# A change to a kernel

A Trainium2 kernel in Tile. Each change is traced through the code before it is run; then its result is given, and at the end why.

## The inputs

From the reference program:

~~~python
D_MODEL = 1024
BATCH = 1
SEQ = 256
DEPTH = 2
CHUNK = 64
MEM_LEN = 256
Q_BLOCK = 128
RMS_EPS = 1e-6
NEG_INF = -1e30
FOX_HEAD_DIM = 64
FOX_HEADS = (D_MODEL // 2) // FOX_HEAD_DIM
DIFF_QK_DIM = 64
DIFF_V_DIM = 2 * DIFF_QK_DIM
DIFF_HEADS = (D_MODEL // 2) // DIFF_V_DIM
ATTN_IN_WIDTH = 3 * FOX_HEADS * FOX_HEAD_DIM + FOX_HEADS + DIFF_HEADS * (4 * DIFF_QK_DIM + DIFF_V_DIM)
MLSTM_HEADS = 4
MLSTM_V_DIM = D_MODEL // MLSTM_HEADS
MLSTM_QK_DIM = MLSTM_V_DIM // 2
MLSTM_CONV = 4
MLSTM_IN_WIDTH = 2 * MLSTM_HEADS * MLSTM_QK_DIM + 2 * MLSTM_HEADS * MLSTM_V_DIM + 2 * MLSTM_HEADS
XATTN_HEADS = 4
XATTN_HEAD_DIM = D_MODEL // XATTN_HEADS
D_FF = 256 * math.ceil(8 * D_MODEL / 3 / 256)
FFN_CONV = 3
N_EVEN = (DEPTH + 1) // 2
N_ODD = DEPTH // 2
GRID_W = 64
CTX_LEN = 256
ROPE_BASE = 10000.0
EPS = 1e-6
MLA_HEADS = 8
MLA_NOPE = 64
MLA_ROPE = 32
MLA_QK = MLA_NOPE + MLA_ROPE
MLA_V = 64
MLA_Q_RANK = 384
MLA_KV_RANK = 256
GQA_HEADS = 8
GQA_KV_HEADS = 2
def setup_inputs(seed=0):
    out = dict(first_inputs(seed))
    for name, value in second_inputs(seed + 1).items():
        if name != "x":
            out[name + "_2"] = value
    return out
def setup_inputs(seed=0):
    import zlib
    import numpy as np
    out = dict(_drawn_inputs(seed))
    spreads = {}
    factors = {'mix_norm': 2.738,
     'xattn_norm': 8.0,
     'mem_norm': 8.0,
     'ffn_norm': 3.289,
     'diff_lk1': 8.0,
     'diff_lq2': 8.0,
     'diff_subln': 5.982,
     'mlstm_b_i': 64.0,
     'mlstm_head_norm': 8.0,
     'ffn_conv_b': 3.367,
     'final_norm': 2.994,
     'ctx_2': 3.317,
     'b_mod_2': 4.074,
     'g_norm1_2': 8.0,
     'g_norm2_2': 6.572,
     'g_cq_2': 8.0,
     'g_ckv_2': 8.0,
     'g_qn_mla_2': 8.0,
     'g_kn_mla_2': 8.0,
     'g_qn_gqa_2': 8.0,
     'g_kn_gqa_2': 8.0,
     'conv_b_2': 8.0}
    for name, (base, spread) in spreads.items():
        noise = np.random.default_rng([zlib.crc32(name.encode()), seed]).standard_normal(out[name].shape)
        drawn = base * np.exp(spread * noise) if base else spread * noise
        out[name] = __import__('jax').numpy.asarray(drawn.astype(out[name].dtype))
    for name, factor in factors.items():
        out[name] = (out[name] * factor).astype(out[name].dtype)
    return out
~~~

## The kernel

This version passes the check below. Parts that the changes do not touch are left out, as marked.

~~~python
import math
from contextlib import ExitStack
from itertools import islice
import concourse.bass as bass
import concourse.tile as tile
from concourse import mybir
F32 = mybir.dt.float32
F32R = mybir.dt.float32r
AF = mybir.ActivationFunctionType
ALU = mybir.AluOpType
AX = mybir.AxisListType
PSUM = bass.MemoryType.PSUM
P = 128
D = 1024
T = 256
FF = 2816
NF = FF // P
NEG = -1e30
EPS = 1e-6
SLOTS, RAWS, SPLITS = 25, 5, 4
ORDER = "NbbbbGQbbKBGVbVVVVOQbOOOQAAAA", "NGQBGKVVQOFOVQVVOAAAOA"
JOB = "at", "at", "mm", "ao"
MERGE = "10F2", "210"
FILL = (1, 0, 0, 0, 0), (4, 0, 0, 1, 0), 0, (5, 0, 0, 0, 0), (5, 1, 0, 1, 0)
BANKS = {"mm": 2, "acc": 2, "at": 2, "tp": 1, "ao": 1}
ROLES = {n: (r.split()[0], k) for r, k in {
    "diag": 3, "junk": 1, "ev": 3, "e y2 u": 4, "pt gg y": 3, "th e1 zq yb fg dr": 3, "sq lg gr mr xs": 2,
    "rb": 1, "qg qm km kg krj ra rb gt mh lamj": 4}.items() for n in r.split()}
class Xt:
    def __init__(self, hi, lo):
        self.hi, self.lo = hi, lo
class Net:
    def __init__(self, ctx, tc, a, out, taps=None):
        self.tc, self.nc, self.a, self.out, self.taps = tc, tc.nc, a, out, taps
        self.ctx = ctx
        self.res = self.pool("res", 1)
        self.sp = self.pool("small", 3)
        self.rawp = self.pool("raw", RAWS)
        self.hlp = self.pool("hl", SPLITS)
        self.ap = self.pool("act", SLOTS)
        self.banks = {t: self.pool(t, n, space=PSUM) for t, n in BANKS.items()}
        self.cp = self.pool("const", 1)
# ... lines 43 to 46 left out
    def pool(self, name, bufs, **k):
        return self.ctx.enter_context(self.tc.tile_pool(name=name, bufs=bufs, **k))
    def use(self, a, b):
        self.alias = {"A": a, "B": b}
    def fill(self, n):
        for _ in range(int(n)):
            next(self.spare, None)
    def tick(self, n=1):
        for _ in range(int(n)):
            next(self.side, None)
    def tap(self, name, t):
        if self.taps is not None and name in self.taps:
            self.nc.sync.dma_start(out=self.taps[name], in_=t)
    def slot(self, shape, dt=F32, name="s", tag="s"):
        return self.ap.tile(shape, dt, name=name, tag=tag, bufs=SLOTS if tag == "s" else 8)
    def work(self, shape, name, dt=F32):
        tag, bufs = ROLES[name]
        return self.wp.tile(shape, dt, name=name, tag=tag, bufs=bufs)
    def small(self, n, name):
        return self.sp.tile([P, n], F32, name=name, tag=f"{name}{n}")
    def bank(self, shape, tag="mm"):
        tag = self.alias.get(tag, tag)
        return self.banks[tag].tile(shape, F32, name=tag, tag=tag)
    def load(self, name, shape, pool=None, src=None, tag=None):
        t = (pool or self.cp).tile(shape, F32, name=name, tag=tag or name)
        self.nc.sync.dma_start(out=t, in_=self.a[name] if src is None else src)
        return t
    def stream(self, name, run=0, short=0):
        return Stream(self, self.a[name], run, short)
    def split(self, src, hi, lo):
        self.nc.scalar.copy(out=hi, in_=src)
        self.nc.vector.tensor_sub(out=lo, in0=src, in1=hi.bitcast(F32))
    def mm3(self, ps, whi, wlo, xhi, xlo, first, last):
        m = self.nc.tensor.matmul
        m(ps, whi, xhi, start=first, stop=False)
        m(ps, whi, xlo, start=False, stop=False)
        m(ps, wlo, xhi, start=False, stop=last)
    def mm3t(self, ps, xhi, xlo, whi, wlo, first, last):
        m = self.nc.tensor.matmul
        m(ps, xhi, whi, start=first, stop=False)
        m(ps, xhi, wlo, start=False, stop=False)
        m(ps, xlo, whi, start=False, stop=last)
    def feat(self, ps, st, ft, x, kt=8):
        hi, lo = st.unit(ft * kt // 8)
        o = (ft * kt % 8) * P
        for k in range(kt):
            w = slice(o + k * P, o + k * P + P)
            self.mm3(ps, hi[:, w], lo[:, w], x[k].hi, x[k].lo, k == 0, k == kt - 1)
    def feats(self, ps, st, ft, xs):
        for i, x in enumerate(xs):
            self.feat(ps[:, i * T:i * T + T], st, ft, x)
    def feat2(self, ps, st, ft, x, along):
        if not along:
            for s in range(2):
                self.feat(ps[:, s], st, ft + s, x)
            return
        us = [st.unit(ft), st.unit(ft + 1)]
        for k in range(8):
            w = slice(k * P, k * P + P)
            for s, (hi, lo) in enumerate(us):
                self.mm3(ps[:, s], hi[:, w], lo[:, w], x[k].hi, x[k].lo, k + s == 0, k + s == 8)
    def feat_pairs(self, st, n, x, emit, base=0):
        for j in range(n // 2):
            ps = self.bank([P, 2, T])
            self.feat2(ps, st, base + 2 * j, x, base + j == 0)
            emit(j, ps)
    def tok(self, st, base, x, nt, emit, width=256, per=4, wide=False, tag="acc", last=False):
        if last:
            us = [st.unit(base + i) for i in range((len(x) + per - 1) // per)]
            for t in range(nt):
                ps, s = self.bank([P, 1, width], tag), slice(t * P, t * P + P)
                for k, v in enumerate(x):
                    hi, lo = us[k // per]
                    w = slice((k % per) * width, (k % per) * width + width)
# ... lines 121 to 124 left out
        ps = [self.bank([P, b, width], tag) for _ in range(nt // b)]
        for k, v in enumerate(x):
            hi, lo = st.unit(base + k // per)
            w = slice((k % per) * width, (k % per) * width + width)
# ... lines 129 to 134 left out
    def new_sums(self, name="ss"):
        ss = self.res.tile([P, 2, 5], F32, name=name, tag=name)
        self.nc.gpsimd.memset(ss[:, :, 4], D * EPS)
        return ss
    def sumsq(self, x, ss, c, ts=(0, 1)):
        for t in ts:
            junk = self.work([P, T], "junk", mybir.dt.bfloat16)
            self.nc.scalar.activation(out=junk, in_=x[:, t, T * c:T * c + T], func=AF.Square, accum_out=ss[:, t, c:c + 1])
    def power(self, out, in_):
        n = in_.shape[-1]
        self.nc.gpsimd.tensor_tensor(out=out, in0=in_, in1=self.mhalf[:, :n], op=ALU.pow)
    def new_xt(self, tag="xt"):
        r = []
        for k in range(8):
            t = self.slot([P, 2, T], F32R, tag, tag)
            if tag == "s":
                self.nc.gpsimd.memset(t[:, 0, :1].bitcast(F32), 0.0)
            r.append(Xt(t[:, 0], t[:, 1]))
        return r
    def joint_xt(self):
        return [Xt(self.slot([P, 512], F32R, "xt", "xt"), self.slot([P, 512], F32R, "xc", "xc")) for _ in range(8)]
    def rstd(self, ss):
        v, r = self.small(2, "nv"), self.small(2, "nr")
        self.nc.vector.tensor_reduce(out=v, in_=ss, axis=AX.X, op=ALU.add)
        self.power(r, v)
        return r
    def begin(self, gain=None):
        self.ss, self.ngain = self.new_sums(), gain
        if gain is not None:
            self.nxt = self.new_xt()
    def chunk(self, c, tag="mm", sums=True):
        nc = self.nc
        if self.ngain is not None:
            ps = self.bank([P, 2, T], tag)
            for i in range(2):
                for t in range(2):
                    nc.tensor.transpose(ps[:, i, t * P:t * P + P], self.x[:, t, T * c + P * i:T * c + P * i + P], self.ident)
            for i in range(2):
                f = 2 * c + i
                self.evac(ps[:, i], self.nxt[f], self.ngain[:, f:f + 1])
        if sums:
            self.sumsq(self.x, self.ss, c)
    def scales(self):
        nc = self.nc
        r = self.rstd(self.ss)
        ps = self.bank([P, T], "tp")
        for t in range(2):
            nc.tensor.matmul(ps[:, t * P:t * P + P], self.one.to_broadcast([P, P]), self.diag(r[:, t:t + 1]), start=True, stop=True)
        rb = self.work([P, T], "rb")
        nc.scalar.copy(out=rb, in_=ps)
        return r, rb.unsqueeze(1).to_broadcast([P, 2, T])
    def rstd1(self, ss, t):
        v, r = self.small(1, "nv"), self.small(1, "nr")
        self.nc.vector.tensor_reduce(out=v, in_=ss[:, t], axis=AX.X, op=ALU.add)
        self.power(r, v)
        return r
    def diag(self, r):
        d = self.work([P, P], "diag")
        self.nc.vector.tensor_scalar(out=d, in0=self.ident, scalar1=r, scalar2=None, op0=ALU.mult)
        return d
    def norm(self, x, ss, gain, shift=None, dst=None):
# ... lines 196 to 208 left out
    def evac(self, ps, d, scale=None, shift=None):
        nc = self.nc
        if shift is not None:
            w = self.work([P, ps.shape[-1]], "ev")
            nc.vector.tensor_scalar(out=w, in0=ps, scalar1=scale, scalar2=shift, op0=ALU.mult, op1=ALU.add)
            nc.scalar.copy(out=d.hi, in_=w)
            nc.vector.tensor_sub(out=d.lo, in0=w, in1=d.hi.bitcast(F32))
        elif scale is not None:
            nc.scalar.activation(out=d.hi, in_=ps, func=AF.Identity, scale=scale)
            nc.vector.scalar_tensor_tensor(out=d.lo, in0=ps, scalar=scale, in1=d.hi.bitcast(F32), op0=ALU.mult, op1=ALU.subtract)
        else:
            nc.scalar.copy(out=d.hi, in_=ps)
            nc.vector.tensor_sub(out=d.lo, in0=ps, in1=d.hi.bitcast(F32))
    def setup(self):
        nc, a = self.nc, self.a
        self.x = self.res.tile([P, 2, D], F32, name="x")
        self.ident = self.load("ident", [P, P], self.res)
# ... lines 226 to 228 left out
        self.mhalf = self.res.tile([P, 16], F32, name="mhalf")
        nc.gpsimd.memset(self.mhalf, -0.5)
        nc.vector.tensor_scalar(out=self.gains, in0=self.gains, scalar1=32.0, scalar2=None, op0=ALU.mult)
        self.one = self.res.tile([P, 1], F32, name="one")
# ... lines 233 to 244 left out
    def masks(self):
        self.tri = self.load("tri", [P, 2, T])
        self.mcausal = self.load("mcausal", [P, 384])
        self.mchunk = self.load("mchunk", [P, 384])
    def sums(self, x, name):
        ss = self.new_sums(name)
        for c in range(4):
            self.sumsq(x, ss, c)
        return ss
    def row(self, i, n):
        return self.ident[:n, i:i + 1].to_broadcast([n, P])
    def add_res(self, c, final=True, job=None):
        def f(s, ps):
            d = self.x[:, s:s + 1, T * c:T * c + T] if job else self.x[:, :, T * c:T * c + T]
            self.nc.vector.tensor_add(out=d, in0=ps, in1=d)
            if job:
                self.sumsq(self.x, self.ss, c, (s,))
                job.part(s)
            elif final:
                self.chunk(c)
        return f
# ... lines 266 to 269 left out
        mx, nb, sm = self.small(n, "mx"), self.small(n, "nb"), self.small(n, "sm")
# ... lines 271 to 280 left out
    def log_sigmoid(self, z, n):
        nc = self.nc
        e, lo = self.small(n, "lse"), self.small(n, "lsl")
        nc.scalar.activation(out=e, in_=z, func=AF.Abs)
        nc.scalar.activation(out=e, in_=e, func=AF.Exp, scale=-1.0)
        nc.scalar.activation(out=e, in_=e, func=AF.Ln, bias=1.0)
        nc.vector.scalar_tensor_tensor(out=lo, in0=z, scalar=0.0, in1=e, op0=ALU.min, op1=ALU.subtract)
        return lo
    def first_tok(self, wname, xt, r, bias):
        v, z = self.slot([P, 2, T], name="v"), self.small(16, "z").rearrange("p (t h) -> p t h", t=2)
        def f(t, ps):
            self.nc.vector.scalar_tensor_tensor(out=z[:, t], in0=ps[:, 0, T:], scalar=r[:, t:t + 1], in1=bias, op0=ALU.mult, op1=ALU.add)
            self.nc.scalar.activation(out=v[:, t], in_=ps[:, 0, :T], func=AF.Identity, scale=r[:, t:t + 1])
        self.tok(self.stream(wname), 0, xt, 2, f, width=264, per=2, wide=True)
        return v, z
    def scaled(self, out, ps, r):
        self.nc.scalar.activation(out=out[:, 0], in_=ps[:, 0], func=AF.Identity, scale=r[:, 0:1])
        self.nc.vector.tensor_scalar(out=out[:, 1], in0=ps[:, 1], scalar1=r[:, 1:2], scalar2=None, op0=ALU.mult)
    def mixer0(self, *fill):
# ... lines 300 to 303 left out
        sf, sv = self.stream("w_qk"), self.stream("w_v")
        def vout(c):
            def f(s, ps):
                v[c] = self.slot([P, 2, T], name="v")
                self.scaled(v[c], ps, r)
            return f
        qk = {}
        def qkout(j, ps):
            qk[j] = self.slot([P, 2, T], name="qk")
            nc.vector.tensor_tensor(out=qk[j], in0=ps, in1=rb, op=ALU.mult)
        def group(g):
            for c in (2 * g, 2 * g + 1)[g == 0:]:
                self.tok(sv, 2 * c - 2, xt, 2, vout(c))
            self.feat_pairs(sf, 8, xt, lambda j, ps: qkout(4 * g + j, ps), base=8 * g)
# ... lines 318 to 323 left out
        fneg = self.cp.tile([8, T], F32, name="fneg", tag="row")
        nc.vector.tensor_scalar(out=fneg, in0=fps, scalar1=-8.0, scalar2=None, op0=ALU.mult)
        frow = self.dram.tile([8, T], F32, name="frow", tag="frow")
        nc.sync.dma_start(out=frow, in_=fneg)
        fm = [self.cp.tile([P, 4, 384], F32, name="fm", tag=f"fm{g}") for g in range(2)]
# ... lines 329 to 343 left out
        nlam = self.cp.tile([P, 1], F32, name="nlam")
# ... lines 345 to 349 left out
        def operand():
            t = self.slot([P, 2, T], F32R)
            o.append(Xt(t[:, 0], t[:, 1]))
            return o[-1]
# ... lines 354 to 411 left out
    def project(self, wname, o, fill, job=None):
        st = self.stream(wname)
        self.fill(fill[0])
        for c in range(4):
            last = job is not None and c == 3
            self.tok(st, 2 * c, o, 2, self.add_res(c, job=job if last else None), last=last)
            self.fill(fill[c + 1])
    def mem_setup(self):
        self.mem = self.res.tile([P, 2, D], F32, name="mem", tag="second")
        for t in range(2):
            self.nc.sync.dma_start(out=self.mem[:, t], in_=self.a["mem"][t])
        self.mss = self.sums(self.mem, "mss")
# ... lines 424 to 428 left out
        def kout(j, ps):
            t = self.slot([P, 2, T], name="mk")
            nc.scalar.copy(out=t, in_=ps)
            k.append(t)
        def vout(t, ps):
            s = self.slot([P, 2, T], name="mv")
            nc.vector.tensor_copy(out=s, in_=ps)
            v.append(s)
# ... lines 437 to 454 left out
        def qout(j, ps):
            q[j] = self.slot([P, 2, T], name="xq")
            nc.scalar.copy(out=q[j], in_=ps)
# ... lines 458 to 485 left out
    def ffn1(self, l, fill):
        nc = self.nc
        xt = self.job.done(self.gains[:, 4 * l + 3])
        cw = self.wp.tile([P, 44, 4], F32, name="cw", tag="cw", bufs=1)
# ... lines 490 to 518 left out
    def mixer1(self, *fill):
# ... lines 520 to 530 left out
        bt = self.cp.tile([P, 2, 4], F32, name="bt")
        ct = self.cp.tile([P, 2, 4], F32, name="ct")
# ... lines 533 to 537 left out
        crow = self.cp.tile([4, T], F32, name="crow", tag="row")
# ... lines 539 to 557 left out
        nm, en = (self.cp.tile([P, 4, 2], F32, name=n) for n in ("nm", "en"))
# ... lines 559 to 573 left out
        v, og = [v0], []
        def vout(t, ps):
            s = self.slot([P, 2, T], name="v")
            self.scaled(s, ps, r)
            v.append(s)
        def gout(t, ps):
            s = self.slot([P, 2, T], name="og")
            for i in range(2):
                nc.scalar.activation(out=s[:, i], in_=ps[:, i], func=AF.Tanh, scale=rh[:, i:i + 1])
            nc.vector.tensor_scalar(out=s, in0=s, scalar1=1.0, scalar2=None, op0=ALU.add)
            og.append(s)
# ... lines 585 to 630 left out
    def modulation(self, l):
        nc = self.nc
        if l == 0:
# ... lines 634 to 638 left out
            self.cs = self.res.tile([P, 8, 32], F32, name="cs")
            nc.gpsimd.memset(self.cs, 0.0)
            nc.vector.tensor_scalar(out=self.cs[:, :, :2], in0=th3, scalar1=0.5, scalar2=None, op0=ALU.mult)
        gates = self.dram.tile([2, 2, 2, 512], F32, name="gates", tag=f"gates{l}")
        cols = {part: self.res.tile([P, 2, 8], F32, name="mc", tag=f"mc{l}{part}") for part in (0, 1, 3, 4)}
        return (cols, gates), self.mod_steps(l, cols, gates)
    def mod_steps(self, l, cols, gates):
        nc = self.nc
        for c3 in range(3):
# ... lines 648 to 650 left out
            for k in range(8):
                for half in range(2):
                    raw = self.rawp.tile([P, 2, 512], F32, name="raw", tag="raw")
# ... lines 654 to 679 left out
    def gate_rows(self, gates, i, streams):
        g = {}
        for s in streams:
            for h in range(2):
                g[s, h] = self.work([P, 512], "gt")
                self.nc.sync.dma_start(out=g[s, h], in_=gates[i, h, s].unsqueeze(0).to_broadcast([P, 512]))
        return g
    def ctx_setup(self):
        self.xc = self.res.tile([P, 2, D], F32, name="xc", tag="second")
        for t in range(2):
            self.nc.sync.dma_start(out=self.xc[:, t], in_=self.a["ctx"][t])
        self.ssc = self.sums(self.xc, "ssc")
        self.rope = self.load("rope", [P, 2, 2, 96], tag="mcausal")
    def rope_table(self, t, g):
        nc = self.nc
        n = g.shape[-1]
        w = n // 2
        r = self.rope[:, :, :, 0:32] if n == 32 else self.rope[:, :, :, 32:96]
        bc = lambda v: v.unsqueeze(1).to_broadcast([P, 2, v.shape[-1]])
        nc.vector.tensor_tensor(out=t[:, 0], in0=r[:, 0], in1=bc(g), op=ALU.mult)
        nc.vector.tensor_tensor(out=t[:, 1, :, :w], in0=r[:, 1, :, :w], in1=bc(g[:, w:]), op=ALU.mult)
        nc.vector.tensor_tensor(out=t[:, 1, :, w:], in0=r[:, 1, :, w:], in1=bc(g[:, :w]), op=ALU.mult)
        return t
    def rotate(self, v, tab):
        nc = self.nc
        _, q, m, n = v.shape
        w = n // 2
        a, b = self.work([P, q, m, n], "ra"), self.work([P, q, m, n], "rb")
        bc = lambda u: u.unsqueeze(2).to_broadcast([P, q, m, u.shape[-1]])
        nc.gpsimd.tensor_tensor(out=a, in0=v, in1=bc(tab[:, 0]), op=ALU.mult)
        nc.vector.tensor_tensor(out=b[:, :, :, :w], in0=v[:, :, :, w:], in1=bc(tab[:, 1, :, :w]), op=ALU.mult)
        nc.vector.tensor_tensor(out=b[:, :, :, w:], in0=v[:, :, :, :w], in1=bc(tab[:, 1, :, w:]), op=ALU.mult)
        nc.vector.tensor_tensor(out=v, in0=a, in1=b, op=ALU.add)
    def take(self, out, ps):
        self.nc.scalar.copy(out=out, in_=ps)
    def head_rstd(self, vs, eps, scale=None, extra=None):
        nc = self.nc
        _, q, m, n = vs[0].shape
# ... lines 718 to 730 left out
    def wide(self, w=512):
        if w == T:
            t = self.slot([P, 2, T], F32R, "hl")
            return Xt(t[:, 0], t[:, 1])
        return Xt(self.slot([P, 512], F32R, "wh"), self.slot([P, 512], F32R, "wl"))
    def part(self, xs, s):
        return [Xt(v.hi[:, s * T:s * T + T], v.lo[:, s * T:s * T + T]) for v in xs]
    def heads_t(self, k, gain, tag="s"):
        nc = self.nc
        tp = self.bank([P, 4, P], "B")
        for h in range(4):
            nc.tensor.transpose(tp[:96, h], k[:, h], self.ident)
        d = self.slot([P, 4, P], name="kq", tag=tag)[:96]
        nc.scalar.activation(out=d, in_=tp[:96], func=AF.Identity, scale=gain)
        return d
    def latent(self, n, base, sf, x, gc, eps, name):
# ... lines 747 to 756 left out
        sm = self.bank([P, 2], "B")
# ... lines 758 to 760 left out
        v, r = self.small(2, "lv"), self.cp.tile([P, 2], F32, name=name, tag=name)
# ... lines 762 to 764 left out
    def layer2_start(self, l, mod):
        nc = self.nc
        L = Layer()
        L.l, (L.cols, L.gates) = l, mod
        gb = self.load("g_rows", [P, 320], src=self.a[f"g_rows{l}"], tag="mchunk")
        L.gc = self.load("g_cols", [P, 9], src=self.a[f"g_cols{l}"])
# ... lines 771 to 774 left out
        L.gr = self.cp.tile([P, 2], F32, name="gr", tag="gr")
        nc.vector.tensor_copy(out=L.gr, in_=gc[:, 0:2])
        nc.gpsimd.memset(L.gr[64:96], 1.0)
        tm = self.cp.tile([P, 2, 2, 2, 32], F32, name="tm", tag="tm")
        tg = self.cp.tile([P, 2, 2, 2, 64], F32, name="tg", tag="tri")
        L.tkm, L.tqm = (self.rope_table(tm[:, i], g[:, 64:]) for i, g in enumerate((gkm, gqm)))
        L.tkg, L.tqg = (self.rope_table(tg[:, i], g) for i, g in enumerate((gkg, gqg)))
        L.kr, L.kx, L.rk, L.rq, L.x = {}, {}, {}, {}, {}
        L.kt, L.v, L.qt, L.ktg, L.vg, L.qtg = {}, {}, {}, {}, {}, {}
        L.om, L.og = {}, {}
        L.qtag = ("s", "xc")[l]
        return L
    def norm1(self, L, s):
        to = L.cols[1][:, s], L.cols[0][:, s], self.new_xt(("xc", "xt")[s])
        L.x[s] = self.jobs[s].done(*to) if s in self.jobs else self.norm(self.xc, self.ssc, *to)
    def kv_grouped(self, L, s):
        nc, gc = self.nc, L.gc
        kv = self.slot([P, 2, 2, P], name="kvg")
        L.ktg[s], L.vg[s] = kv[:, 0], kv[:, 1]
        L.kr[s] = kr = self.cp.tile([P, 2, 1, 32], F32, name="kr", tag=f"kr{s}")
        L.kx[s] = kx = self.cp.tile([P, 2], F32, name="kx", tag=f"kx{s}")
        def f(t, ps):
            nc.vector.tensor_copy(out=L.vg[s][:, t], in_=ps[:, 0, 160:288])
            nc.scalar.copy(out=kr[:, t, 0], in_=ps[:, 0, 0:32])
            j = self.work([P, 32], "krj")
            nc.scalar.activation(out=j, in_=kr[:, t, 0], func=AF.Square, accum_out=kx[:, t:t + 1])
            if s and t:
                self.rotate(kr, L.tkm)
            k = self.work([P, 1, 2, 64], "kg")
            self.take(k, ps[:, :, 32:160].rearrange("p t (m n) -> p t m n", n=64))
            r = self.head_rstd([k], 64 * EPS)
            nc.vector.tensor_tensor(out=k, in0=k, in1=r.unsqueeze(3).to_broadcast([P, 1, 2, 64]), op=ALU.mult)
            if s:
                self.rotate(k, L.tkg[:, :, t:t + 1])
            tp = self.bank([P, P], "B")
            nc.tensor.transpose(tp, k.rearrange("p t m n -> p (t m n)"), self.ident)
            if s:
                nc.scalar.copy(out=L.ktg[s][:, t], in_=tp)
            else:
                nc.scalar.activation(out=L.ktg[s][:, t], in_=tp, func=AF.Identity, scale=gc[:, 2:3])
        self.tok(self.stream(f"w_a{L.l}"), 0, L.x[s], 2, f, width=288, per=2, wide=True, tag="A")
    def q_grouped(self, L, s):
        nc = self.nc
        def gout(c):
            def f(i, ps):
# ... lines 820 to 826 left out
                for t in range(2):
                    for j in range(2):
                        nc.tensor.transpose(tp[:, t, j], q[:, t, 2 * j:2 * j + 2].rearrange("p m n -> p (m n)"), self.ident)
                L.qtg[s, c] = self.slot([P, 2, 2, P], name="qtg", tag=L.qtag)
                if s:
                    nc.scalar.copy(out=L.qtg[s, c], in_=tp)
                else:
                    nc.scalar.activation(out=L.qtg[s, c], in_=tp, func=AF.Identity, scale=L.gc[:, 3:4])
            return f
        sq = self.stream(f"w_q{L.l}")
        for c in range(2):
            self.tok(sq, 2 * c, L.x[s], 2, gout(c), tag="A")
            yield
    def kv_latent(self, L, s):
        nc, gc = self.nc, L.gc
        z, rk = self.latent(2, 0, self.stream(f"w_f{L.l}"), L.x[s], gc[:, 4:6], 256 * EPS, f"rk{s}")
        yield
        kr, kx = L.kr[s], L.kx[s]
        def kout(c):
            def f(_, ps):
# ... lines 847 to 850 left out
                h = self.head_rstd([k[:, :, :, :64] for k in ks], 96 * EPS, rk, kx)
                h2 = self.small(8, "h2").rearrange("p (t m) -> p t m", m=4)
                nc.vector.tensor_tensor(out=h2, in0=h, in1=rk.unsqueeze(2).to_broadcast([P, 2, 4]), op=ALU.mult)
                for t in range(2):
# ... lines 855 to 860 left out
        def vout(c):
            def f(_, ps):
                L.v[s, c] = self.slot([P, 2, T], name="vm")
                for t in range(2):
                    nc.scalar.activation(out=L.v[s, c][:, t], in_=ps[:, t], func=AF.Identity, scale=rk[:, t:t + 1])
            return f
        su = self.stream(f"w_ukv{L.l}")
        for c in range(4):
            self.tok(su, c, z, 2, kout(c) if c < 2 else vout(c - 2), per=2, tag="A")
            yield
    def q_latent(self, L, s):
        nc = self.nc
        z, rq = self.latent(3, 2, self.stream(f"w_f{L.l}"), L.x[s], L.gc[:, 6:9], 384 * EPS, f"rq{s}")
        yield
        def qout(half):
            def f(t, ps):
                rs = rq[:, t:t + 1]
                q = self.work([P, 1, 4, 96], "qm")
                self.take(q, ps.rearrange("p t (m n) -> p t m n", n=96))
                h = self.head_rstd([q], 96 * EPS, rs)
                h2 = self.small(4, "h2")
                nc.vector.tensor_scalar(out=h2, in0=h[:, 0], scalar1=rs, scalar2=None, op0=ALU.mult)
                nc.vector.tensor_tensor(out=q[:, 0], in0=q[:, 0], in1=h2.unsqueeze(2).to_broadcast([P, 4, 96]), op=ALU.mult)
                if s:
                    self.rotate(q[:, :, :, 64:], L.tqm[:, :, t:t + 1])
                L.qt[s, t, half] = self.heads_t(q[:, 0], (L.gr if s else L.gc)[:96, 1:2], L.qtag)
            return f
        su = self.stream(f"w_uq{L.l}")
        for half in range(2):
            self.tok(su, 3 * half, z, 2, qout(half), width=384, per=1, wide=True, tag="A")
            yield
    def attend_latent(self, L, s):
        return self.attend(s, L.om,
                           lambda j, i, t: L.qt[s, t, (2 * j + i) // 4][:, (2 * j + i) % 4],
                           lambda j, i, u: L.kt[u // 2, u % 2, (2 * j + i) // 4][:, (2 * j + i) % 4],
                           lambda j, i, u: L.v[u // 2, j // 2][:, u % 2, 64 * (2 * (j % 2) + i):64 * (2 * (j % 2) + i) + 64])
    def attend_grouped(self, L, s):
        return self.attend(s, L.og,
                           lambda j, i, t: L.qtg[s, j // 2][64 * i:64 * i + 64, t, j % 2],
                           lambda j, i, u: L.ktg[u // 2][64 * i:64 * i + 64, u % 2],
                           lambda j, i, u: L.vg[u // 2][:, u % 2, 64 * i:64 * i + 64])
    def layer2(self, L, last):
        def beside(n):
            self.use("at", "tp")
            self.tick(n)
            self.use("mm", "acc")
        gs = {"K": self.kv_grouped, "G": self.q_grouped, "V": self.kv_latent, "Q": self.q_latent, "O": self.attend_grouped, "A": self.attend_latent}
        gs = {n: g(L, 1) for n, g in gs.items() if n != "K"}
        four = None
        ss = (1,) if last else (0, 1)
        xs = lambda: [L.x[s] for s in ss]
        merge = self.merge(L.l, ss)
        for o in ORDER[last]:
            if o == "N":
                self.norm1(L, 1)
            elif o == "K":
                self.kv_grouped(L, 1)
            elif o == "F":
                four = self.fourier(self.stream(f"w_f{L.l}"), xs(), ss)
            elif o in "bB":
                beside(1 if o == "b" else 99)
            else:
                next(gs[o], None)
        for o in MERGE[last]:
            if o == "F":
                four = self.fourier(self.stream(f"w_f{L.l}"), xs(), ss)
            else:
                merge(int(o), (L.om, L.og, four)[int(o)], xs())
        self.mix_out(L, merge.ys, ss)
        return self.ffn2(L, ss, last)
    def attend(self, s, out, qf, kf, vf):
        nc = self.nc
        nk = 4 if s else 2
        for j in range(4):
            ops = self.bank([P, 2, P], "ao")
            for t in range(2):
                pts = []
                pss = [self.bank([P, nk, P], "at") for i in range(2)]
                for u in range(nk):
                    for i in range(2):
                        nc.tensor.matmul(pss[i][:, u], qf(j, i, t), kf(j, i, u), start=True, stop=True)
                for i, ps in enumerate(pss):
                    nb, sm = self.small(1, "nb"), self.small(1, "sm")
                    nc.vector.tensor_reduce(out=nb, in_=ps, axis=AX.XY, op=ALU.max, negate=True)
                    e = self.work([P, nk, P], "e")
                    nc.scalar.activation(out=e, in_=ps, func=AF.Exp, bias=nb, accum_out=sm)
                    rs = self.small(1, "rs")
                    nc.vector.reciprocal(out=rs, in_=sm)
                    nc.vector.tensor_scalar(out=e, in0=e, scalar1=rs, scalar2=None, op0=ALU.mult)
                    tp = self.bank([P, nk, P], "tp")
                    for u in range(nk):
                        nc.tensor.transpose(tp[:, u], e[:, u], self.ident)
                    pt = self.work([P, nk, P], "pt")
                    nc.scalar.copy(out=pt, in_=tp)
                    pts.append(pt)
                for u in range(nk):
                    for i in range(2):
                        nc.tensor.matmul(ops[64 * i:64 * i + 64, t], vf(j, i, u), pts[i][:, u], start=(u == 0), stop=(u == nk - 1))
            if j % 2 == 0:
                o = self.slot([P, 2, T], name="oa")
            out[s, j] = o[:, j % 2]
            nc.scalar.copy(out=out[s, j], in_=ops.rearrange("p t q -> p (t q)"))
            yield
    def fourier(self, sf, xs, ss):
        nc = self.nc
        W = len(xs) * T
        cc = self.wide(T)
        raw = self.work([P, T], "dr")
        nc.sync.dma_start(out=raw, in_=self.a["dft_c"])
        self.split(raw, cc.hi, cc.lo)
        cl = []
        for t in range(2):
            raw = self.work([P, 512], "dr")
            nc.sync.dma_start(out=raw, in_=self.a["dft_l"][t])
            c = self.wide()
            self.split(raw, c.hi, c.lo)
            cl.append(c)
        out = {}
        for g in range(4):
            ps = self.bank([P, W])
            self.feats(ps, sf, 5 + g, xs)
            x = self.wide(W)
            self.evac(ps, x)
            op = self.bank([P, W], "ao")
            for s in range(len(xs)):
                ps = self.bank([P, 2, T], "acc")
                for t in range(2):
                    c = slice((2 * s + t) * P, (2 * s + t) * P + P)
                    self.mm3t(ps[:, t], x.hi[:, c], x.lo[:, c], cc.hi, cc.lo, True, True)
                u = self.wide()
                self.evac(ps.rearrange("p t c -> p (t c)"), u)
                n = 0
                for t in range(2):
                    for k in range(2):
                        w = slice(t * T + k * P, t * T + k * P + P)
                        r = slice(k * T, k * T + T)
                        self.mm3(op[:, s * T:s * T + T], u.hi[:, w], u.lo[:, w], cl[t].hi[:, r], cl[t].lo[:, r], n == 0, n == 3)
                        n += 1
            if len(xs) > 1 or g % 2 == 0:
                of = self.slot([P, 512], name="of")
            o = of[:, (W * g) % 512:(W * g) % 512 + W]
            nc.scalar.copy(out=o, in_=op)
            for n, s in enumerate(ss):
                out[s, g] = o[:, n * T:n * T + T]
        return out
    def merge(self, l, ss):
        nc = self.nc
        W = 2 * len(ss) * P
        st = self.stream(f"w_gb{l}")
        def f(i, branch, xs):
            o = []
            for j in range(4):
                o.append(self.wide(W))
                for n, s in enumerate(ss):
                    w = slice(n * T, n * T + T)
                    self.split(branch[s, j], o[j].hi[:, w], o[j].lo[:, w])
            first = not f.ys
            for n in range(8):
                ps = self.bank([P, W])
                self.feats(ps, st, 12 * i + 3 * (n // 2) + n % 2, xs)
                th = self.work([P, W], "th")
                nc.scalar.activation(out=th, in_=ps, func=AF.Tanh, scale=0.5)
                ps = self.bank([P, W], "acc")
                self.feat(ps, st, 2 * (12 * i + 3 * (n // 2) + 2) + n % 2, o, kt=4)
                if first and (len(ss) > 1 or n % 2 == 0):
                    y = self.slot([P, 512], name="y")
                    f.ys += [y] if len(ss) > 1 else [y[:, :T], y[:, T:]]
                d = f.ys[n] if first else self.work([P, W], "yb")
                nc.vector.scalar_tensor_tensor(out=d, in0=th, scalar=1.0, in1=ps, op0=ALU.add, op1=ALU.mult)
                if not first:
                    nc.vector.tensor_add(out=f.ys[n], in0=f.ys[n], in1=d)
        f.ys = []
        return f
    def mix_out(self, L, ys, ss):
        nc = self.nc
        W = 2 * len(ss) * P
        yx = []
        for y in ys:
            d = self.wide(W)
            nc.scalar.activation(out=d.hi, in_=y, func=AF.Identity, scale=0.5)
            nc.vector.scalar_tensor_tensor(out=d.lo, in0=y, scalar=0.5, in1=d.hi.bitcast(F32), op0=ALU.mult, op1=ALU.subtract)
            yx.append(d)
        gt = self.gate_rows(L.gates, 0, ss)
        self.begin2(ss)
        so = self.stream(f"w_o{L.l}")
        cols = L.cols
        self.xt2 = self.new_xt() if len(ss) == 1 else self.joint_xt()
        def done(s):
            self.jobs[s].done(cols[4][:, s], cols[3][:, s], self.xt2 if len(ss) == 1 else self.part(self.xt2, s))
        for c in range(4):
            self.tok(so, 2 * c, yx, len(ss) * 2, self.gated(gt, c, ss, last=c == 3, done=done), last=c == 3)
    def begin2(self, ss):
        self.begin()
        if 0 in ss:
            self.ssc = self.new_sums("ssc")
        self.jobs = {s: Norm(self, (getattr(self, "xc", None), self.x)[s], (getattr(self, "ssc", None), self.ss)[s]) for s in ss}
    def gated(self, gt, c, ss, sums=True, final=False, last=False, done=None):
        nc = self.nc
        def f(i, ps):
            s, ts = (ss[i // 2], (i % 2,)) if last else (ss[i], (0, 1))
            x, sm = ((self.xc, getattr(self, "ssc", None)), (self.x, self.ss))[s]
            n = len(ts)
            w = self.work([P, n, T], "gr")
# ... lines 1064 to 1067 left out
            if final:
                nc.sync.dma_start(out=self.out[0, ts[0] * P:(ts[0] + n) * P, c * T:c * T + T].rearrange("(t p) c -> p t c", p=P), in_=d)
            elif sums:
                self.sumsq(x, sm, c, ts)
                if last:
                    self.jobs[s].part(ts[0])
# ... lines 1074 to 1076 left out
    def ffn2(self, L, ss, last):
        nc, l, cols = self.nc, L.l, L.cols
        ns, W = len(ss), len(ss) * T
        xt = self.xt2
        cw = self.wp.tile([P, 22, 2, 4], F32, name="cw", tag="cw", bufs=1)
        nc.sync.dma_start(out=cw, in_=self.a[f"conv2_{l}"])
        nc.vector.tensor_scalar(out=cw[:, :, 1], in0=cw[:, :, 1], scalar1=0.5, scalar2=None, op0=ALU.mult)
        gt = self.gate_rows(L.gates, 1, ss)
        self.begin2(ss)
        if not last:
            mod, self.side = self.modulation(l + 1)
        up, down = self.stream(f"w_up2_{l}"), self.stream(f"w_dn2_{l}", 3, 768)
        for js in (range(0, 11), range(11, 22)):
            hs = []
            for j in js:
                self.tick(2)
                ys = []
                for s in range(2):
                    ps = self.bank([P, ns, T], ("mm", "acc")[s])
                    self.feat(ps.rearrange("p s t -> p (s t)"), up, 2 * j + s, xt)
                    w = cw[:, j, s]
                    y = self.work([P, ns, T], "y2")
                    nc.scalar.activation(out=y, in_=ps, func=AF.Identity, scale=w[:, 1:2], bias=w[:, 3:4])
                    nc.vector.scalar_tensor_tensor(out=y[:, :, 1:], in0=ps[:, :, :T - 1], scalar=w[:, 0:1], in1=y[:, :, 1:], op0=ALU.mult, op1=ALU.add)
                    nc.vector.scalar_tensor_tensor(out=y[:, :, :T - 1], in0=ps[:, :, 1:], scalar=w[:, 2:3], in1=y[:, :, :T - 1], op0=ALU.mult, op1=ALU.add)
                    ys.append(y.rearrange("p s t -> p (s t)"))
                th = self.work([P, W], "th")
                nc.scalar.activation(out=th, in_=ys[0], func=AF.Tanh, scale=0.5)
                nc.vector.scalar_tensor_tensor(out=th, in0=th, scalar=1.0, in1=ys[0], op0=ALU.add, op1=ALU.mult)
                nc.vector.tensor_mul(out=th, in0=th, in1=ys[1])
                hs.append(self.wide(W))
                self.split(th, hs[-1].hi, hs[-1].lo)
            base = js[0] // 11 * 3
            if base == 0 or last:
                for c in range(4):
                    self.tick()
                    end = last and base > 0
                    self.tok(down, 6 * c + base, hs, 2 * ns, self.gated(gt, c, ss, base > 0, end, end and c == 3), last=end and c == 3)
                continue
            for s in ss:
                for c in range(4):
                    self.tick(s == 0 or c == 0)
                    self.tok(self.stream(f"w_dn2_{l}", 3, 768), 6 * c + base, self.part(hs, s), 2, self.gated(gt, c, (s,), last=c == 3), last=c == 3)
                if s == 0:
                    nxt = self.layer2_start(l + 1, mod)
                    self.side = self.context(nxt, False)
                    self.use("at", "tp")
        self.use("mm", "acc")
        return None if last else nxt
    def context(self, L, queries):
        self.norm1(L, 0)
        yield
        self.kv_grouped(L, 0)
        yield
        if queries:
            yield from self.q_grouped(L, 0)
        yield from self.kv_latent(L, 0)
        if queries:
            yield from self.q_latent(L, 0)
            yield from self.attend_grouped(L, 0)
            yield from self.attend_latent(L, 0)
    def pt3(self, e):
        tp = self.bank([P, 384], "tp")
        for n in range(3):
            self.nc.tensor.transpose(tp[:, n * P:n * P + P], e[:, [0, 128, 256][n]:[0, 128, 256][n] + P], self.ident)
        pt = self.work([P, 384], "pt")
        self.nc.scalar.copy(out=pt, in_=tp)
        return pt
class Layer:
    pass
class Norm:
    def __init__(self, net, x, ss):
        self.net, self.x, self.ss = net, x, ss
    def part(self, t):
        net = self.net
        r = net.rstd1(self.ss, t)
        if not t:
            self.ps = [net.bank([P, 2, T], n) for n in JOB]
        d = net.diag(r)
        for f in range(8):
            net.nc.tensor.matmul(self.ps[f // 2][:, f % 2, t * P:t * P + P], self.x[:, t, f * P:f * P + P], d, start=True, stop=True)
    def done(self, gain, shift=None, dst=None):
        dst = dst or self.net.new_xt()
        for f in range(8):
            self.net.evac(self.ps[f // 2][:, f % 2], dst[f], gain[:, f:f + 1], None if shift is None else shift[:, f:f + 1])
        return dst
class Final(Norm):
    def __init__(self, net):
        super().__init__(net, net.x, net.new_sums("ssf"))
        self.g = []
        for h in range(2):
            g = net.work([P, 512], "fg")
            net.nc.sync.dma_start(out=g, in_=net.a["fin_row"][:, 512 * h:512 * h + 512])
            net.nc.vector.tensor_scalar(out=g, in0=g, scalar1=32.0, scalar2=None, op0=ALU.mult)
            self.g.append(g)
    def part(self, t):
        net = self.net
        r = net.rstd1(net.ss, t)
        for h in range(2):
            d = self.x[:, t, 512 * h:512 * h + 512]
            net.nc.vector.scalar_tensor_tensor(out=d, in0=d, scalar=r, in1=self.g[h], op0=ALU.mult, op1=ALU.mult)
            for c in (2 * h, 2 * h + 1):
                net.sumsq(self.x, self.ss, c, (t,))
        super().part(t)
class Stream:
    def __init__(self, net, ap, run=0, short=0):
        self.net, self.ap, self.done, self.raw = net, ap, {}, {}
        self.n, self.w = ap.shape[0], ap.shape[2]
        self.run, self.short = run, short
    def width(self, i):
        return self.short if self.run and i % self.run == self.run - 1 else self.w
    def unit(self, i):
        if i not in self.done:
            net, w = self.net, self.width(i)
            raw = net.rawp.tile([P, 1024], F32, name="raw", tag="raw")
            net.nc.sync.dma_start(out=raw[:, :w], in_=self.ap[i, :, :w])
            hi = net.hlp.tile([P, 1024], F32R, name="hi", tag="hi")
            lo = net.hlp.tile([P, 1024], F32R, name="lo", tag="lo")
            net.split(raw[:, :w], hi[:, :w], lo[:, :w])
            self.done = {i: (hi, lo)}
        return self.done[i]
def lay(i):
# ... lines 1199 to 1202 left out
    def fmode(w):
        k, n = w.shape
        return c(w.reshape(k // P, P, n // P, P).transpose(2, 1, 0, 3).reshape(-1, P, k))
    def tmode(w, width=256, per=4):
        k, n = w.shape
        kt = k // P
        return c(w.reshape(kt // per, per, P, n // width, width).transpose(3, 0, 2, 1, 4).reshape(-1, P, per * width))
    def down(w):
        z = np.zeros((P, w.shape[1]), w.dtype)
        return tmode(np.concatenate([w[:11 * P], z, w[11 * P:], z]))
    def cols(v):
        return v.reshape(-1, P).T
    def pairs(w):
        k, n = w.shape
        return fmode(w.reshape(k, 2, NF, P).transpose(0, 2, 1, 3).reshape(k, n))
    def convs(w, b):
        return c(np.concatenate([w, b[None]]).reshape(4, 2, NF, P).transpose(3, 2, 1, 0).reshape(P, 2 * NF, 4))
# ... lines 1220 to 1254 left out
    for l in range(2):
# ... lines 1256 to 1276 left out
        r[f"g_cols{l}"] = c(np.concatenate([np.stack([pad(gk), pad(gq), np.tile(gkg, 2), np.tile(gqg, 2)], 1),
# ... lines 1278 to 1297 left out
def body(tc, a, out, taps=None, upto=99):
    with ExitStack() as ctx:
# ... lines 1300 to 1303 left out
        def spare():
            net.mem_setup()
            yield from net.mem_kv(0)
            yield from net.mem_kv(1)
            net.ctx_setup()
            part["L"] = net.layer2_start(0, mod)
            yield from net.context(part["L"], True)
# ... lines 1311 to 1330 left out
        L = net.layer2(part["L"], False)
# ... lines 1332 to 1335 left out
def kernel(**inputs):
# ... lines 1337 to 1340 left out
    for name, a in lay(inputs).items():
        arrays[f"in_{name}_dram"] = a
        aps[name] = nc.dram_tensor(f"in_{name}_dram", a.shape, mybir.dt.from_np(a.dtype), kind="ExternalInput").ap()
    out = nc.dram_tensor("out_0_dram", (1, T, D), F32, kind="ExternalOutput").ap()
# ... lines 1345 to 1349 left out
~~~

## The check

Each version is built for the chip and then run in the instruction-level simulator with its race detector on. The run must end, and the outputs must be finite and agree with the reference within bounds. A version can fail by a data race, a semaphore race, a deadlock, NaN or inf, wrong values, a read of memory that it has not written, or a refusal by the build. The simulator fills memory that was never written with NaN and refuses most reads of bytes that still belong to an earlier tile. Tile gives a tile its slot at its first write; tiles of one tag take their slots in the order in which the code first writes them, while other ready work may be reordered; a deadlock over slots is found when the kernel is built.

## Change 1, to the kernel above

~~~diff
--- before.py
+++ after.py
@@ -17,8 +17,8 @@
 NF = FF // P
 NEG = -1e30
 EPS = 1e-6
-SLOTS, RAWS, SPLITS = 25, 5, 4
-ORDER = "NbbbbGQbbKBGVbVVVVOQbOOOQAAAA", "NGQBGKVVQOFOVQVVOAAAOA"
+SLOTS, RAWS, SPLITS = 29, 5, 4
+ORDER = "NbbbbGbbbbQbbbbKBG" + 5 * "VO" + "OOOOOQAAQ" + 8 * "A", "NGQBGK" + 4 * "OF" + 5 * "OV" + "OQAQA" + 8 * "2A"
 JOB = "at", "at", "mm", "ao"
 MERGE = "10F2", "210"
 FILL = (1, 0, 0, 0, 0), (4, 0, 0, 1, 0), 0, (5, 0, 0, 0, 0), (5, 1, 0, 1, 0)
@@ -906,62 +906,77 @@
             self.use("mm", "acc")
         gs = {"K": self.kv_grouped, "G": self.q_grouped, "V": self.kv_latent, "Q": self.q_latent, "O": self.attend_grouped, "A": self.attend_latent}
         gs = {n: g(L, 1) for n, g in gs.items() if n != "K"}
-        four = None
+        four = {}
         ss = (1,) if last else (0, 1)
-        xs = lambda: [L.x[s] for s in ss]
         merge = self.merge(L.l, ss)
+        def beyond(o):
+            if o not in gs:
+                xs = [L.x[s] for s in ss]
+                gs[o] = self.fourier(self.stream(f"w_f{L.l}"), xs, ss, four) if o == "F" else merge(int(o), (L.om, L.og, four)[int(o)], xs)
+            return gs[o]
         for o in ORDER[last]:
             if o == "N":
                 self.norm1(L, 1)
             elif o == "K":
                 self.kv_grouped(L, 1)
-            elif o == "F":
-                four = self.fourier(self.stream(f"w_f{L.l}"), xs(), ss)
             elif o in "bB":
                 beside(1 if o == "b" else 99)
             else:
-                next(gs[o], None)
+                next(beyond(o), None)
         for o in MERGE[last]:
-            if o == "F":
-                four = self.fourier(self.stream(f"w_f{L.l}"), xs(), ss)
-            else:
-                merge(int(o), (L.om, L.og, four)[int(o)], xs())
+            for _ in beyond(o):
+                pass
         self.mix_out(L, merge.ys, ss)
         return self.ffn2(L, ss, last)
     def attend(self, s, out, qf, kf, vf):
         nc = self.nc
         nk = 4 if s else 2
-        for j in range(4):
-            ops = self.bank([P, 2, P], "ao")
-            for t in range(2):
-                pts = []
-                pss = [self.bank([P, nk, P], "at") for i in range(2)]
-                for u in range(nk):
-                    for i in range(2):
-                        nc.tensor.matmul(pss[i][:, u], qf(j, i, t), kf(j, i, u), start=True, stop=True)
-                for i, ps in enumerate(pss):
-                    nb, sm = self.small(1, "nb"), self.small(1, "sm")
-                    nc.vector.tensor_reduce(out=nb, in_=ps, axis=AX.XY, op=ALU.max, negate=True)
-                    e = self.work([P, nk, P], "e")
-                    nc.scalar.activation(out=e, in_=ps, func=AF.Exp, bias=nb, accum_out=sm)
-                    rs = self.small(1, "rs")
-                    nc.vector.reciprocal(out=rs, in_=sm)
-                    nc.vector.tensor_scalar(out=e, in0=e, scalar1=rs, scalar2=None, op0=ALU.mult)
-                    tp = self.bank([P, nk, P], "tp")
-                    for u in range(nk):
-                        nc.tensor.transpose(tp[:, u], e[:, u], self.ident)
-                    pt = self.work([P, nk, P], "pt")
-                    nc.scalar.copy(out=pt, in_=tp)
-                    pts.append(pt)
-                for u in range(nk):
-                    for i in range(2):
-                        nc.tensor.matmul(ops[64 * i:64 * i + 64, t], vf(j, i, u), pts[i][:, u], start=(u == 0), stop=(u == nk - 1))
-            if j % 2 == 0:
-                o = self.slot([P, 2, T], name="oa")
-            out[s, j] = o[:, j % 2]
-            nc.scalar.copy(out=out[s, j], in_=ops.rearrange("p t q -> p (t q)"))
+        es, pts, o, ops = {}, {}, {}, {}
+        def logits(j, t):
+            pss = [self.bank([P, nk, P], "at") for i in range(2)]
+            for u in range(nk):
+                for i in range(2):
+                    nc.tensor.matmul(pss[i][:, u], qf(j, i, t), kf(j, i, u), start=True, stop=True)
+            r = []
+            for ps in pss:
+                nb, sm = self.small(1, "nb"), self.small(1, "sm")
+                nc.vector.tensor_reduce(out=nb, in_=ps, axis=AX.XY, op=ALU.max, negate=True)
+                r.append(self.work([P, nk, P], "e"))
+                nc.scalar.activation(out=r[-1], in_=ps, func=AF.Exp, bias=nb, accum_out=sm)
+                rs = self.small(1, "rs")
+                nc.vector.reciprocal(out=rs, in_=sm)
+                nc.vector.tensor_scalar(out=r[-1], in0=r[-1], scalar1=rs, scalar2=None, op0=ALU.mult)
+            return r
+        def turned(e):
+            tp = self.bank([P, nk, P], "tp")
+            for u in range(nk):
+                nc.tensor.transpose(tp[:, u], e[:, u], self.ident)
+            pt = self.work([P, nk, P], "pt")
+            nc.scalar.copy(out=pt, in_=tp)
+            return pt
+        def values(j, t):
+            if not t:
+                ops[j] = self.bank([P, 2, P], "ao")
+            for u in range(nk):
+                for i in range(2):
+                    nc.tensor.matmul(ops[j][64 * i:64 * i + 64, t], vf(j, i, u), pts[j, t][i][:, u], start=(u == 0), stop=(u == nk - 1))
+            if t:
+                if j % 2 == 0:
+                    o[0] = self.slot([P, 2, T], name="oa")
+                out[s, j] = o[0][:, j % 2]
+                nc.scalar.copy(out=out[s, j], in_=ops[j].rearrange("p t q -> p (t q)"))
+        units = [(j, t) for j in range(4) for t in range(2)]
+        for n in range(10):
+            if n < 8:
+                es[n] = logits(*units[n])
+            if 0 < n < 9:
+                pts[units[n - 1]] = [turned(es[n - 1][0])]
+            if n > 1:
+                values(*units[n - 2])
+            if 0 < n < 9:
+                pts[units[n - 1]].append(turned(es[n - 1][1]))
             yield
-    def fourier(self, sf, xs, ss):
+    def fourier(self, sf, xs, ss, out):
         nc = self.nc
         W = len(xs) * T
         cc = self.wide(T)
@@ -975,7 +990,6 @@
             c = self.wide()
             self.split(raw, c.hi, c.lo)
             cl.append(c)
-        out = {}
         for g in range(4):
             ps = self.bank([P, W])
             self.feats(ps, sf, 5 + g, xs)
@@ -1002,7 +1016,7 @@
             nc.scalar.copy(out=o, in_=op)
             for n, s in enumerate(ss):
                 out[s, g] = o[:, n * T:n * T + T]
-        return out
+            yield
     def merge(self, l, ss):
         nc = self.nc
         W = 2 * len(ss) * P
@@ -1029,6 +1043,7 @@
                 nc.vector.scalar_tensor_tensor(out=d, in0=th, scalar=1.0, in1=ps, op0=ALU.add, op1=ALU.mult)
                 if not first:
                     nc.vector.tensor_add(out=f.ys[n], in0=f.ys[n], in1=d)
+                yield
         f.ys = []
         return f
     def mix_out(self, L, ys, ss):
~~~

### Trace

1. The diff, hunk by hunk.
 - Constants: `SLOTS` goes from 25 to 29 (tag "s" of pool "act"), and both `ORDER` strings change.
 - `layer2`: `four` becomes a dict. `beyond(o)` makes generators for "F" and for the merge digits. The `MERGE` loop drains them.
 - `attend`: becomes a software pipeline of 10 steps with `logits`, `turned` and `values`. It touches banks "at", "tp" and "ao", the work tags of `e` and `pt`, and slots `oa` of tag "s".
 - `fourier`: takes `out`, and yields after each `g`.
 - `merge`: yields after each `n`.

2. Do the orders exhaust each generator? `q_grouped` has 2 steps, `kv_latent` 1 + 4 = 5, `q_latent` 1 + 2 = 3, `attend` 10, `fourier` 4 and a merge 8. `ORDER[0]` has G 2, V 5, Q 1 + 2 = 3, O 5 + 5 = 10 and A 2 + 8 = 10. `ORDER[1]` has G 2, V 5, Q 3 ("NGQ", then two in "OQAQA"), O 4 + 5 + 1 = 10, A 2 + 8 = 10, F 4 and "2" 8. Every product is written before `mix_out`.

3. Are operands present when read under the early starts? In "QAAQ" the second Q writes `L.qt[1, t, 0]` for both t. The two A steps run `logits(0, 0)` and `logits(0, 1)`, which read heads 0 and 1, so index `(2j+i)//4` is 0. The next Q gives half 1 before j = 2. In layer 1 "OQAQA" works the same way: first A is unit (0, 0), second is (0, 1). O needs `L.ktg` of both streams: "B" gives 99 ticks, while `context` with queries now has 2 + 2 + 5 + 3 + 10 + 10 = 32 steps, so stream 0 is finished by then if `self.side` carries it. How the spare and side generators are joined in `body` is left out. Names resolve: `four` is a dict filled in place, and "2" first runs after the fourth F.

4. Merge as a generator: `first = not f.ys` is evaluated at the first `next`, after the eight-part `split` loop. Layer 1 starts "2" first with `f.ys` empty. By the time "1" starts, `f.ys` holds eight entries, so `first` is False and it adds. Layer 0 drains 1, then 0, then F, then 2. Sums are complete in both.

5. `attend` work buffers. Trip n = 0: `logits(0,0)` writes two `e`. n = 1: two more, four live in a tag of 4; `turned(es[0][0])` and `turned(es[0][1])` finish the first two. n = 2: new `e` tiles take those two. `pt` has 3: at n = 2 the live ones are both of unit 0 and the first of unit 1; `values(0,0)` then frees two before `turned(es[1][1])`. At n = 9 only `values(3,1)` runs. The pipeline by itself closes.

6. PSUM bank "ao" has `"ao": 1`. `values` allocates `ops[j]` when t = 0, writes it, and copies it out only in `values(j,1)`, one step later. So `ops[j]` now spans a yield, which the old body never did (it yielded after the copy). For j = 0: first write at n = 2, last read at n = 3. Which work placed in that gap also needs "ao"? `fourier` does: `op = self.bank([P, W], "ao")`; V and the merge steps use "mm" and "acc", and `heads_t` uses "B".

7. Layer 1 runs "OF" four times: O n=0, F g=0, O n=1, F g=1, O n=2, F g=2, O n=3, F g=3. The first two F steps find no open `ops`. At O n=2 `values(0,0)` writes `ops[0]` into the only slot. F g=2 then wants `op`, whose first `mm3` must wait until `ops[0]` is released. Release needs the matmuls of `values(0,1)` and `nc.scalar.copy(out=out[s, j], in_=ops[j]...)`, both written in code after F g=2.

8. Can the scheduler simply pull O n=3 forward? The matmuls of `values(0,1)` read `pts[0,1]`, whose two tiles were both made in n = 2, and write the half t = 1 of `ops[0]`, which already has its slot. Nothing in F g=2 feeds them, so they can go early. The question narrows to the copy.

9. The copy's destination is `o[0] = self.slot([P, 2, T], name="oa")`, made at n = 3 because `j % 2 == 0`, with tag "s" by default. This copy is the first write of that `oa`. F g=2, with `len(xs)` equal to 1 and `g % 2 == 0`, makes `of = self.slot([P, 512], name="of")`, also of tag "s", and its first write is `nc.scalar.copy(out=o, in_=op)`. In code order that write precedes the `oa` write. Tiles of one tag get their slots in the order of their first writes in the code, so `oa` cannot be given a slot before `of`.

10. The ring then is:
 - `of` (g = 2) is written from `op`, so it waits for the `op` matmuls.
 - `op` waits for the one "ao" slot held by `ops[0]`.
 - `ops[0]` is released only after its copy into `oa`.
 - `oa` waits behind the first write of `of` in tag "s".
 Twenty-nine slots do not help, since the bar is the order, not the number. Every element is fixed by printed lines: `BANKS`, the strings, the two `slot` calls. Nothing lets one edge go, because `of` for g = 2 is a fresh tile; g = 0's tile served g = 0 and 1.

11. Does the same ring occur elsewhere? Layer 0 runs F only in `MERGE[0]`, with all ten O and A steps done, so no `ops` is open. In "VO" and "2A" the interposed tag "s" tiles depend on "mm" and "acc" only, so `oa` is merely later. F g=3 follows n = 3, where `ops[0]` closes, and it reuses the g = 2 `of`. Only the third F of layer 1 falls in a gap.

12. Space: four more slots of tag "s" at 2 KiB are 8 KiB per partition. The Trainium skill's SBUF page puts about 208 KiB as usable, but widths of several pools are in left-out lines, so no total can be formed. The engines are unchanged, and "ao" is still read by ScalarE, which may read PSUM.

13. Weighing: the cycle of step 10 is certain on every schedule that respects first-write order within a tag, and it is found when the kernel is built. The space growth is only possible, and the unseen joins in `body` give no firm fault. The forecast is a deadlock over slots between bank "ao" and tag "s" at the third `F` of layer 1.

Verdict before the run: it deadlocks (chance of passing: 4 in 100).

### Result

The version deadlocked.

~~~text
DeadlockException: Deadlock detected!
Tile ss_24619 (needed by I-24620, InstMemset from kernel.py::137) is waiting for a slot of tag 'ss' (without tag= or offset=, a tile's tag is its name) of pool 'res' (bufs=1); all of that tag's slots are held by ss_24262.
Tile ao_21727 (needed by I-21739, InstMatmult from kernel.py::81) is waiting for a slot of tag 'ao' (without tag= or offset=, a tile's tag is its name) of pool 'ao' (bufs=1); all of that tag's slots are held by ao_21677.
Tile pt_21909 (needed by I-21910, InstTensorCopy from kernel.py::955) is waiting for a slot of tag 'pt' (without tag= or offset=, a tile's tag is its name) of pool 'work' (bufs=3); all of that tag's slots are held by pt_21784, pt_21801, pt_21893.
Tile mm_21947 (needed by I-21954, InstMatmult from kernel.py::81) is waiting for a slot of tag 'mm' (without tag= or offset=, a tile's tag is its name) of pool 'mm' (bufs=2); all of that tag's slots are held by mm_21803, mm_21911.
Tile hi_22292 (needed by I-22294, InstTensorCopy from kernel.py::77) is waiting for a slot of tag 'hi' (without tag= or offset=, a tile's tag is its name) of pool 'hl' (bufs=4); all of that tag's slots are held by hi_21950, hi_22044, hi_22145, hi_22247.
Tile tp_22018 (needed by I-22019, InstMatmult from kernel.py::953) is waiting for a slot of tag 'tp' (without tag= or offset=, a tile's tag is its name) of pool 'tp' (bufs=1); all of that tag's slots are held by tp_21904.
Tile raw_22448 (needed by I-22449, InstDMACopy from kernel.py::1207) is waiting for a slot of tag 'raw' (without tag= or offset=, a tile's tag is its name) of pool 'raw' (bufs=5); all of that tag's slots are held by raw_22290, raw_22322, raw_22334, raw_22346, raw_22436.
Tile at_22194 (needed by I-22196, InstMatmult from kernel.py::939) is waiting for a slot of tag 'at' (without tag= or offset=, a tile's tag is its name) of pool 'at' (bufs=2); all of that tag's slots are held by at_22093, at_22094.
[cut]
~~~

## Trying a fix

Step 10 found this ring. The message's ao_21727, needed by I-21739 from line 81, is the `op` of layer 1's third F. Its only slot is held by ao_21677, the `ops[0]` opened by the third O. The repair tried here keeps each F outside an open `ops`.

~~~diff
--- before.py
+++ after.py
@@ -19,5 +19,5 @@
 EPS = 1e-6
 SLOTS, RAWS, SPLITS = 29, 5, 4
-ORDER = "NbbbbGbbbbQbbbbKBG" + 5 * "VO" + "OOOOOQAAQ" + 8 * "A", "NGQBGK" + 4 * "OF" + 5 * "OV" + "OQAQA" + 8 * "2A"
+ORDER = "NbbbbGbbbbQbbbbKBG" + 5 * "VO" + "OOOOOQAAQ" + 8 * "A", "NGQBGK" + "OFOFOOFOOF" + 4 * "VO" + "VQAQA" + 8 * "2A"
 JOB = "at", "at", "mm", "ao"
 MERGE = "10F2", "210"
~~~

The four F steps now follow O trips 0, 1, 3 and 5, where every `ops` is closed, so `op` can take the one "ao" slot. Layer 1 still has 10 O, 5 V, 4 F and 10 A steps. At most three `pt` and four `e` tiles are live, and the known tag "s" tiles stay below 29. The left-out parts of `latent` or the total SBUF space could still hide a fault, but the printed order closes. Chance of passing: 87 in 100.

The patched version passed the check.

The pass confirms that the new order, with every F where `ops` is closed, ends the deadlock; it was not run on a chip. Only the third F stood in an open place before. The fourth already followed O trip 3, where `ops[0]` closes, so its move to trip 5 was not called for by this ring. The patch cures the fault for the check. It gives up the third F between the third and fourth O, and V now leads each VO pair, a shift that no run tested alone. A tag of its own for `oa` is another, untested place, at a cost in space.

## Why change 1 failed

The check's text gives the deciding rule: a tile gets its slot at its first write, and tiles of one tag are first written in code order. An open tile of a one-slot tag is therefore safe only if its closing copy need not follow a request for that same slot. Before the change, `attend` copied `ops` out before each `yield`, so no `F` met an open one.

On a chip. The build stops while the instructions are being ordered, so no program exists and nothing reaches a chip.

The trace in hindsight. Steps 6 to 10 decided it, and they hold: `ops[0]` spans a yield, F g=2 asks for the single "ao" slot, and the order of `of` before `oa` in tag "s" keeps the copy from being pulled forward. One count in step 4 is loose: the `split` loop has eight parts in layer 0 but four in layer 1, where `ss` has one stream; nothing else depends on it.

The message confirms the "ao" wait. The "s" edge of step 9 has no printed line of its own. Step 3 left the join in `body` open and step 12 the space total; the patched version keeps both and passed, which settles them for this check. No second fault showed behind the first.

To carry over. When a loop body is turned into a pipeline that yields while open tiles hold every slot of a tag, here its only one, check every step the order string puts in that gap for the same tag, and check whether the closing copy's new tile must follow that step's first writes in another tag.
